# A change to a kernel

A Trainium2 kernel in Tile. Each change is traced through the code before it is run; then its result is given, and at the end why.

## The inputs

From the reference program:

~~~python
D_MODEL = 1024
BATCH = 1
SEQ = 1024
DEPTH = 1
GRID_W = 64
CTX_LEN = 256
D_HYENA = 512
HYENA_ORDER = 2
FILTER_EMB = 33
FILTER_WIDTH = 64
FILTER_TARGET = 1e-2
FAST_DECAY_PCT = 0.3
SLOW_DECAY_PCT = 1.5
N_HEADS = 4
HEAD_DIM = 64
D_ATTN = N_HEADS * 2 * HEAD_DIM
ROPE_BASE = 10000.0
Q_BLOCK = 128
D_FF = ((8 * D_MODEL + 3 * 256 - 1) // (3 * 256)) * 256
EPS = 1e-6
OFF_Q = (HYENA_ORDER + 1) * D_HYENA
OFF_K = OFF_Q + D_ATTN
OFF_V = OFF_K + D_ATTN
OFF_G = OFF_V + D_ATTN
N_COLS = OFF_G + 2 * D_MODEL
kernel_name = 'hybrid_hyena_diffattn_dit_block'
~~~

The reference program's inputs, by name, type and shape:

~~~text
x: float32 [1, 1024, 1024]
c: float32 [1, 1024]
ctx: float32 [1, 256, 1024]
c_ctx: float32 [1024]
w_ada: float32 [1, 1024, 6144]
b_ada: float32 [1, 6144]
g_mix_pre: float32 [1, 1024]
g_mix_post: float32 [1, 1024]
g_ffn_pre: float32 [1, 1024]
g_ffn_post: float32 [1, 1024]
w_in: float32 [1, 1024, 5120]
hy_conv_w: float32 [1, 3, 1536]
hy_conv_b: float32 [1, 1536]
hy_f_w1: float32 [1, 33, 64]
hy_f_b1: float32 [1, 64]
hy_f_w2: float32 [1, 64, 64]
hy_f_b2: float32 [1, 64]
hy_f_w3: float32 [1, 64, 2048]
hy_f_b3: float32 [1, 2048]
hy_f_freq: float32 [1, 64]
hy_bias: float32 [1, 2, 512]
lambda_q1: float32 [1, 64]
lambda_k1: float32 [1, 64]
lambda_q2: float32 [1, 64]
lambda_k2: float32 [1, 64]
att_subln_g: float32 [1, 128]
w_hy_up: float32 [1, 512, 1024]
w_att_up: float32 [1, 512, 1024]
w_out: float32 [1, 1024, 1024]
w_ffn_gate: float32 [1, 1024, 2816]
w_ffn_up: float32 [1, 1024, 2816]
w_ffn_down: float32 [1, 2816, 1024]
~~~

## The kernel

This version passes the check below. Parts that the changes do not touch are left out, as marked.

~~~python
import math
import numpy as np
import concourse.bass as bass
import concourse.tile as tile
from concourse import mybir
from concourse.masks import make_identity
F32 = mybir.dt.float32
F32R = mybir.dt.float32r
I32 = mybir.dt.int32
AF = mybir.ActivationFunctionType
ALU = mybir.AluOpType
AX = mybir.AxisListType
PSUM = bass.MemoryType.PSUM
DRAM = bass.MemoryType.DRAM
P = 128
L, D, C, DFF = 1024, 1024, 256, 2816
KD = D // P
NMIN = 40
NF = DFF // P
# ... lines 20 to 22 left out
NQUAD, NPAIR, NGEN = 4, 4, 8
# ... lines 24 to 27 left out
NHK, NUT = 3, 2
NKB = 3
NS, NTR = 3, 2
NHY = 6
FILL3 = ((10, 0), (1, 11), (2, 12), (3, 4, 5))
NGT = 16
NAB = 2
NGB = 12
UPO = (0, 0, 1, 1)
AP1 = 0
FCUT = (1, 0, 0, 0)
FCUT3 = (2, 2, 2, 0)
S0 = (0, 1, 4, 5)
S2 = (14, 16, 18, 20, 22)
S1 = (2, 4, 11, 13)
# ... lines 43 to 49 stand in the diff
MAGIC = 12582912.0
RSQ0 = float(0x5F375A00)
PI2_A = 6.28125
PI2_B = float(np.float32(2 * math.pi - 6.28125))
LAM_INIT = 0.8 - 0.6
V_BADA, V_GMPRE, V_GMPOST, V_GFPRE, V_GFPOST = 0, 48, 56, 64, 72
V_CW, V_CB, V_DB, V_SUB = 80, 116, 128, 136
NV = 137
def block_kernel(tc, xT, ctxT, cvec, cT, wada1, wada, vecs, lamv, dbias, zT, fw1, fw2, fv, fw3, decay, mfs, mis, rope,
                 win, wup, wout, wgate, wupf, wdown, outT):
    nc = tc.nc
# ... lines 61 to 73 stand in the diff
        (eng or V).tensor_tensor(out=out, in0=a, in1=b, op=op)
    def stt(out, a, s, b, op0, op1):
        V.scalar_tensor_tensor(out=out, in0=a, scalar=s, in1=b, op0=op0, op1=op1)
    def ts(out, a, s1, s2, op0, op1, eng=None):
        (eng or V).tensor_scalar(out=out, in0=a, scalar1=s1, scalar2=s2, op0=op0, op1=op1)
    def act(out, in_, func, bias=0.0, scale=1.0, **k):
        A.activation(out=out, in_=in_, func=func, bias=bias, scale=scale, **k)
    def f(ap):
        return ap.bitcast(F32)
    def rawdma(out, in_, eng=None):
        (eng or nc.sync).dma_start(out=f(out) if out.dtype == F32R else out,
                                   in_=f(in_) if in_.dtype == F32R else in_)
    import contextlib
    root = contextlib.ExitStack()
    def pool(name, bufs=1, side=None, **k):
        return tc.tile_pool(name=name, bufs=bufs, side=side, **k)
    cp = root.enter_context(pool("consts", side="left"))
    dp = root.enter_context(pool("scratch", space=DRAM))
    wp = root.enter_context(pool("wring", side="left"))
    ident = cp.tile([P, P], F32, name="ident")
    make_identity(nc, ident)
    ones = cp.tile([P, P], F32, name="ones")
    G.memset(ones, 1.0)
    vec = cp.tile([P, NV], F32, name="vec")
    nc.sync.dma_start(out=vec, in_=vecs)
    cols = cp.tile([P, 64], F32, name="cols")
    lamc = cp.tile([P, 4], F32, name="lamc")
    mcol = cp.tile([P, 48], F32, name="mcol")
    def wload_raw(src, nk=8):
        raw = wp.tile([P, nk * P], F32, tag="wraw", bufs=2, name="wraw")
        nc.sync.dma_start(out=raw if len(src.shape) == 2 else raw.rearrange("p (h q) -> p h q", h=2), in_=src)
        return raw
    def wload(src, nk=8, neng=None):
        return wsplit(wload_raw(src, nk), nk, neng)
    def wsplit(raw, nk=8, neng=None):
        hi = wp.tile([P, nk * P], F32R, tag="whi", bufs=2, name="whi")
        lo = wp.tile([P, nk * P], F32R, tag="wlo", bufs=2, name="wlo")
        A.copy(out=hi, in_=raw)
        tt(lo, raw, f(hi), ALU.subtract, neng or LO[0])
        return hi, lo
    def proj(ps, whi, wlo, xs, start=True, stop=True):
        n = len(xs)
        seq = [(whi, 0, k) for k in range(n)] + [(wlo, 0, k) for k in range(n)] + [(whi, 1, k) for k in range(n)]
        for i, (w, j, k) in enumerate(seq):
            T.matmul(out=ps, lhsT=w[:, k * P:(k + 1) * P], rhs=xs[k][j],
                     start=start and i == 0, stop=stop and i == len(seq) - 1)
    def silu_bc(dst, eng=None):
        (eng or nc.sync).dma_start(out=dst, in_=cvec.broadcast_to([P, D]))
        act(dst, dst, AF.Silu)
    def ada_tile(dstcol, sbc, j, tag_pool, nb=NWA):
        w = tag_pool.tile([P, D], F32, tag="wada", bufs=nb, name="wada_t")
        nc.sync.dma_start(out=w, in_=wada[j - 16])
        V.tensor_tensor_reduce(out=w, in0=w, in1=sbc, scale=1.0, scalar=vec[:, V_BADA + j:V_BADA + j + 1],
                               op0=ALU.mult, op1=ALU.add, accum_out=dstcol)
    def rsqrt_tail(r, m, q):
        ri = r.bitcast(I32)
        ts(ri, m.bitcast(I32), 1, None, ALU.logical_shift_right, ALU.bypass)
        ts(ri, ri, -1.0, RSQ0, ALU.mult, ALU.add)
        for _ in range(3):
            tt(q, r, m, ALU.mult)
            stt(q, q, -0.5, r, ALU.mult, ALU.mult)
            stt(r, q, 1.5, r, ALU.add, ALU.mult)
    def rstd_dg(pt, acc, n, dim, sp, tag, bufs, dtag="dg"):
        nb = n // P
        ss = pt.tile([P, 512], F32, tag=tag, bufs=bufs, name="ss")
        for b in range(nb):
            T.matmul(out=ss[:, b:b + 1], lhsT=acc[:, b * P:(b + 1) * P], rhs=ones[:, 0:1], start=True, stop=True)
        r = sp.tile([P, 4], F32, tag="rs", bufs=2, name="rs")
        m = sp.tile([P, 4], F32, tag="rs_m", bufs=2, name="rs_m")
        q = sp.tile([P, 4], F32, tag="rs_q", bufs=2, name="rs_q")
        ts(m[:, :nb], ss[:, :nb], 1.0 / dim, EPS, ALU.mult, ALU.add)
        rsqrt_tail(r[:, :nb], m[:, :nb], q[:, :nb])
        dg = sp.tile([P, n], F32, tag=dtag, bufs=1, name="dg")
        for b in range(nb):
            ts(dg[:, b * P:(b + 1) * P], ident, r[:, b:b + 1], None, ALU.mult, ALU.bypass)
        return dg
    def diag_bc(pt, dg, n, tag, bufs):
        bc = pt.tile([P, 512], F32, tag=tag, bufs=bufs, name="bc")
        T.matmul(out=bc[:, :n], lhsT=ones, rhs=dg, start=True, stop=True)
        return bc
    def rstd_bc(pt, acc, n, dim, sp, tag, bufs):
        return diag_bc(pt, rstd_dg(pt, acc, n, dim, sp, tag, bufs), n, tag, bufs)
    hstack = contextlib.ExitStack()
    hp = hstack.enter_context(pool("h", side="left"))
    h_hi = [None] * KD
    h_lo = [None] * KD
    kspec = [[dp.tile([P, 8, 512], F32, name=f"kspec{o}{c}") for c in range(2)] for o in range(2)]
    praw = [dp.tile([P, L], F32, name=f"praw{i}") for i in range(12)]
    graw = [dp.tile([P, L], F32, name=f"graw{i}") for i in range(16)]
    zs = [[dp.tile([P, L], F32R, name=f"zs{j}{i}") for i in range(4)] for j in range(2)]
    qs = [[dp.tile([P, L], F32R, name=f"qs{j}{i}") for i in range(4)] for j in range(2)]
    ks = [[dp.tile([P, L + C], F32R, name=f"ks{j}{i}") for i in range(4)] for j in range(2)]
    vs = [[dp.tile([P, 10, P], F32R, name=f"vs{j}{i}") for i in range(4)] for j in range(2)]
    ys = [dp.tile([P, L], F32, name=f"ys{i}") for i in range(4)]
    yn = [[dp.tile([P, L], F32R, name=f"yn{j}{i}") for i in range(3)] for j in range(2)]
    gstk = contextlib.ExitStack()
    gpl = gstk.enter_context(pool("gt", side="left"))
    pacc = gstk.enter_context(pool("pacc", bufs=2, side="right", space=PSUM))
    fstack = contextlib.ExitStack()
    fp = fstack.enter_context(pool("fft", side="right"))
    pf = fstack.enter_context(pool("pf", bufs=6, side="left", space=PSUM))
# ... lines 175 to 180 left out
    RE, IM = slice(0, 256), slice(256, 512)
    SLOT = {0: 0, 2: 1, 1: 2, 3: 3}
    def pm_i(out, a, b, sign):
        minus, plus = (ALU.subtract, ALU.add) if sign > 0 else (ALU.add, ALU.subtract)
# ... lines 185 to 188 left out
    def dft8_even(S, sign, out):
        t02, t13 = pair(), pair()
        tt(t02, S[:, 0::2], S[:, 1::2], ALU.add)
        tt(t13, S[:, 0::2], S[:, 1::2], ALU.subtract)
        tt(out[:, 0], t02[:, 0], t02[:, 1], ALU.add)
        tt(out[:, 1], t02[:, 0], t02[:, 1], ALU.subtract)
        pm_i(out[:, 2:4], t13[:, 0], t13[:, 1], sign)
    def dft8_odd(D, sign, out, d3neg=False):
        ab, U, Q = pair(), pair(), pair()
        tt(ab[:, 0], D[:, 2], D[:, 3], ALU.add if d3neg else ALU.subtract)
        tt(ab[:, 1], D[:, 2], D[:, 3], ALU.subtract if d3neg else ALU.add)
        pm_i(U, D[:, 0], D[:, 1], sign)
        pm_i(Q, ab[:, 0], ab[:, 1], sign)
        fl_ = lambda t: t.rearrange("p a b -> p (a b)")
        stt(fl_(out[:, 0:2]), fl_(Q), SQ, fl_(U), ALU.mult, ALU.add)
        stt(fl_(out[:, 2:4]), fl_(Q), -SQ, fl_(U), ALU.mult, ALU.add)
    def sd_from_psum(p0, p1, S, D, slot):
        xb = fp.tile([P, 512], F32, tag="xb", bufs=2, name="xb")
        A.copy(out=xb, in_=p1)
        tt(S[:, slot], p0, xb, ALU.add)
        tt(D[:, slot], p0, xb, ALU.subtract)
    def gscale(dst, gcol, sccol):
        ts(dst, sccol, 1.0, gcol, ALU.add, ALU.mult)
    fstk = contextlib.ExitStack()
    fl = fstk.enter_context(pool("filt", side="right"))
# ... lines 214 to 233 left out
        ap2 = [pacc.tile([P, 512], F32, tag="acc", name="ada_ps") for z in range(2)]
# ... lines 235 to 257 left out
    def sin_arg(ps, bcol):
        ys_ = fp.tile([P, 4, 512], F32, tag="quad", bufs=NQUAD, name="sy")
        y, kk = ys_[:, 0], ys_[:, 1]
# ... lines 261 to 267 left out
    ps = psf()
    for n in range(2):
        T.matmul(out=ps[n * 64:(n + 1) * 64, :], lhsT=w1, rhs=zt[:, n * 512:(n + 1) * 512], start=True, stop=True)
    act(hd1, sin_arg(ps, fvt[:, 0:1]), AF.Sin)
    ps = psf()
    for n in range(2):
        hs = slice(n * 64, (n + 1) * 64)
        T.matmul(out=ps[hs, :], lhsT=w2[hs, :], rhs=hd1[hs, :], start=True, stop=True)
# ... lines 276 to 278 left out
    A.copy(out=hd_hi, in_=hdf)
    tt(hd_lo, hdf, f(hd_hi), ALU.subtract)
    xk = []
    def load_x(ks):
        for k in ks:
            xk.append(hp.tile([P, L], F32, tag="hx", bufs=8, name="xk"))
            nc.sync.dma_start(out=xk[k], in_=xT[k])
    def matrices(dst, src, tile):
        d5 = dst.rearrange("p (j r) q m -> p j r (q m)", j=2)
        for r in (0, 2, 1, 3):
            raw = tile()
# ... lines 290 to 293 left out
        matrices(mf, mfs, lambda: wp.tile([P, 1024], F32, tag="wraw", bufs=2, name="mraw"))
# ... lines 295 to 298 left out
    def filter_spec(o, c):
# ... lines 300 to 305 left out
        A.copy(out=fh, in_=fr)
# ... lines 307 to 310 left out
        def make(r):
# ... lines 312 to 314 left out
            cs = slice(r * P, (r + 1) * P)
# ... lines 316 to 332 left out
        def sd(r, S, D):
            p0 = spec(r)
            p1 = spec(r + 4)
# ... lines 336 to 341 left out
    def x_stats():
        acc = fp.tile([P, L], F32, tag="quad", bufs=NQUAD, name="acc")
        act(acc, xk[0], AF.Square)
        for k in range(1, KD):
            sq = fp.tile([P, L], F32, tag="pair", bufs=NPAIR, name="sq")
# ... lines 347 to 354 left out
        for n in range(2):
            dg = gpl.tile([P, 512], F32, tag="gt", bufs=2, name="dg")
            for b in range(4):
                ts(dg[:, b * P:(b + 1) * P], ident, rq[:, 8 + n * 4 + b:9 + n * 4 + b], None, ALU.mult, ALU.bypass)
            bc = psf("bc")
            T.matmul(out=bc, lhsT=ones, rhs=dg, start=True, stop=True)
            bcs.append(bc)
    def x_scale(k):
        for n in range(2):
            sl = slice(n * 512, (n + 1) * 512)
# ... lines 365 to 369 left out
        A.copy(out=h_hi[k], in_=x)
# ... lines 371 to 404 left out
    def raw_tile(m, dst, ps_tile=None, gt_tile=None):
        whi, wlo = wload(win[m])
        for n in range(2):
            ps = ps_tile() if ps_tile else pacc.tile([P, 512], F32, tag="acc", name="ps")
# ... lines 409 to 412 left out
    start = dict(
        A=lambda: ada_ps.update({0: ada_rows(0)}), B=lambda: ada_ps.update({1: ada_rows(1)}),
# ... lines 415 to 417 left out
        G=lambda: [modulate(k) for k in range(4)], H=lambda: [modulate(k) for k in range(4, KD)],
# ... lines 419 to 428 left out
    def hyena_conv(m, dst):
        raw = yp.tile([P, L + 2], F32, tag="cv", bufs=1, name="cv")
# ... lines 431 to 435 left out
        act(dst, v(1), AF.Identity, bias=vec[:, V_CB + m:V_CB + m + 1], scale=w[1])
# ... lines 437 to 440 left out
    def fftconv(u, o, c, p, filler):
        by_r = lambda t: t.rearrange("p h (a r) -> p h r a", r=8)
        S, D_ = quad(), quad()
        for r in (0, 2, 1, 3):
            pt = psf()
# ... lines 446 to 460 left out
        def times_k(X, half):
            for b in range(2):
                kk = yp.tile([P, 2, 512], F32, tag="hk", bufs=NHK, name="kk")
# ... lines 464 to 499 left out
        H = quad()
# ... lines 501 to 504 left out
        H = quad()
# ... lines 506 to 509 left out
    def hyena_out(c, z):
        for h in range(2):
            hi = yp.tile([P, L], F32R, tag="hk", bufs=NHK, name="zhi")
            lo = yp.tile([P, L], F32R, tag="hk", bufs=NHK, name="zlo")
# ... lines 514 to 522 left out
    def raws(*ms):
        for m in ms:
            raw_tile(m, praw[m])
    tiles = [(m, praw[m]) for m in (2, 3, 6, 7, 8, 9, 10, 11)] + [(24 + j, graw[j]) for j in range(NGT)]
# ... lines 527 to 545 left out
    at = contextlib.ExitStack()
# ... lines 547 to 550 left out
    def pacc_tile(name="ps"):
        if pc:
            return pc[0].tile([P, 512], F32, tag="acc", name=name)
# ... lines 554 to 557 left out
        V.tensor_tensor_reduce(out=lamt[:, i * 128:i * 128 + 64], in0=lamt[:, i * 128:i * 128 + 64],
                               in1=lamt[:, i * 128 + 64:i * 128 + 128], scale=1.0, scalar=0.0,
                               op0=ALU.mult, op1=ALU.add, accum_out=lamc[:, i:i + 1])
# ... lines 561 to 568 left out
    def v_out(hd, vT, t0, nt):
        pt = pa.tile([P, 512], F32, tag="tr", bufs=NTR, name="pt")
# ... lines 571 to 574 left out
        A.copy(out=vh[:, :nt * P], in_=pt[:, :nt * P])
# ... lines 576 to 579 left out
        ps = pacc_tile()
# ... lines 581 to 583 left out
        A.copy(out=kh[:, :C], in_=ps[:, :C])
# ... lines 585 to 588 left out
        ps = pacc_tile()
        proj(ps[:, :C], whi, wlo, chx)
        vT = ap.tile([P, 512], F32, tag="raw", bufs=3, name="vT")
        A.copy(out=vT[:, :C], in_=ps[:, :C])
        v_out(hd, vT, 8, 2)
    def qk_tile(m, dst, ctx=None):
        whi, wlo = wload(win[m])
        for n in range(2):
            sl = slice(n * 512, (n + 1) * 512)
            ps = pacc_tile()
            proj(ps, whi, wlo, hx[n])
            sw = ap.tile([P, 512], F32, tag="raw", bufs=3, name="sw")
# ... lines 601 to 605 left out
            hi = ap.tile([P, 512], F32R, tag="hl", bufs=6, name="qhi")
            lo = ap.tile([P, 512], F32R, tag="hl", bufs=6, name="qlo")
# ... lines 608 to 613 left out
    def v_tile(hd, ctx=None):
        whi, wlo = wload(win[20 + hd])
# ... lines 616 to 618 left out
            vT = ap.tile([P, 512], F32, tag="raw", bufs=3, name="vT")
# ... lines 620 to 637 left out
    bc = rstd_bc(pa, csq[:, 0], C, D, xp, "tr", NTR)
# ... lines 639 to 643 left out
        A.copy(out=c_hi[:, k], in_=cx[:, k])
# ... lines 645 to 660 left out
    def load_head(hd):
        KS = []
        for i in range(2):
            KS.append(a2.tile([P, L + C], F32R, tag="KS", bufs=NKB, name="KS"))
            for j in range(2):
                rawdma(KS[i][j * 64:(j + 1) * 64], ks[j][hd][i * 64:(i + 1) * 64])
        VH = a2.tile([P, 10, P], F32R, tag="VH", bufs=NKB, name="VH")
        VL = a2.tile([P, 10, P], F32R, tag="VH", bufs=NKB, name="VL")
        rawdma(VH, vs[0][hd])
        rawdma(VL, vs[1][hd])
        return KS, VH, VL
    def attn_group(hd, hl, qg, mid):
        KS, VH, VL = hl
        Q = []
        for j in range(2):
            q = a2.tile([P, 2, 256], F32R, tag="Q", bufs=4, name="Q")
            src = qs[j][hd][:, qg * 256:(qg + 1) * 256].rearrange("(i d) t -> d i t", i=2)
            for z in range(2):
                rawdma(q[z * 64:(z + 1) * 64], src)
            Q.append(q)
        av = []
        for qt in range(2):
            st_ = a2.tile([P, 12], F32, tag="st", bufs=4, name="st_")
            pp = []
            for i in range(2):
                pr = a2.tile([P, L + C], F32, tag="P", bufs=NP, name="pr")
                prev = None
                for c, (c0, cn) in enumerate(((0, 512), (512, 512), (1024, 256))):
                    S = psS.tile([P, 512], F32, tag="S", bufs=NS, name="S")
                    for j in range(2):
                        T.matmul(out=S[:, :cn], lhsT=Q[j][:, i, qt * P:(qt + 1) * P],
                                 rhs=KS[i][:, c0:c0 + cn], start=j == 0, stop=j == 1)
                    mc = st_[:, 6 + 3 * i + c:7 + 3 * i + c]
                    V.tensor_scalar(out=pr[:, c0:c0 + cn], in0=S[:, :cn], scalar1=-0.125, scalar2=prev,
                                    op0=ALU.mult, op1=ALU.min, accum_out=mc)
                    prev = mc
                act(pr, pr, AF.Exp, bias=prev, scale=-1.0, accum_out=st_[:, 2 + i:3 + i])
                pp.append(pr)
            V.reciprocal(out=st_[:, 4:6], in_=st_[:, 2:4])
            tt(st_[:, 5:6], st_[:, 5:6], neglam, ALU.mult)
            act(pp[1], pp[1], AF.Copy, scale=st_[:, 5:6])
            stt(pp[0], pp[0], st_[:, 4:5], pp[1], ALU.mult, ALU.add)
            av.append(pp[0])
# ... lines 704 to 706 left out
        for kp in range(5):
            pt = pa.tile([P, 512], F32, tag="tr", bufs=NTR, name="pt")
            for b in range(2):
                for qt in range(2):
                    kt = 2 * kp + b
                    T.transpose(out=pt[:, b * 256 + qt * P:b * 256 + (qt + 1) * P],
                                in_=av[qt][:, kt * P:(kt + 1) * P], identity=ident)
            ah = a2.tile([P, 512], F32R, tag="ah", bufs=2, name="ah")
            al = a2.tile([P, 512], F32R, tag="al", bufs=3, name="al")
            A.copy(out=ah, in_=pt)
            tt(al, pt, f(ah), ALU.subtract)
            for b in range(2):
                kt = 2 * kp + b
                xs = slice(b * 256, (b + 1) * 256)
                T.matmul(out=pv[:, :256], lhsT=VH[:, kt], rhs=ah[:, xs], start=kt == 0, stop=False)
                T.matmul(out=pv[:, :256], lhsT=VL[:, kt], rhs=ah[:, xs], start=False, stop=False)
                T.matmul(out=pv[:, :256], lhsT=VH[:, kt], rhs=al[:, xs], start=False, stop=kt == 9)
        ov = a2.tile([P, 256], F32, tag="ov", bufs=2, name="ov")
        A.copy(out=ov, in_=pv[:, :256])
        nc.sync.dma_start(out=ys[hd][:, qg * 256:(qg + 1) * 256], in_=ov)
        sq = a2.tile([P, 256], F32, tag="osq", bufs=1, name="osq")
        act(sq, pv[:, :256], AF.Square)
        for qt in range(2):
            T.matmul(out=pv[:, 256 + qt:257 + qt], lhsT=sq[:, qt * P:(qt + 1) * P], rhs=ones[:, 0:1],
                     start=True, stop=True)
        c0 = hd * 8 + qg * 2
        V.tensor_copy(out=ssall[:, c0:c0 + 2], in_=pv[:, 256:258])
    ms_ = contextlib.ExitStack()
    left = {}
    def open_mix():
        hstack.close()
        zp = ms_.enter_context(pool("zmix", side="left"))
# ... lines 739 to 741 left out
        zq = left["zs"].enter_context(pool("zq", side="left"))
        left["z"] = [[zq.tile([P, L], F32R, name=f"z{j}{i}") for i in range(4)] for j in range(2)]
        for j in range(2):
            for i in range(4):
                rawdma(left["z"][j][i], zs[j][i])
    def up_tile(m, b, src, acc_pool):
        whi, wlo = wload(wup[m][:, b * 512:(b + 1) * 512], 4)
        mix = left["mix"][m]
        for n in range(2):
            sl = slice(n * 512, (n + 1) * 512)
            g = []
            for j in range(2 * b):
                g.append(left["gp"].tile([P, 512], F32, tag="g", bufs=NGB, name="g"))
                nc.sync.dma_start(out=g[j], in_=graw[j * 8 + m][:, sl])
            ps = acc_pool()
            proj(ps, whi, wlo, [(src[0][k][:, sl], src[1][k][:, sl]) for k in range(4)])
            yield n, sl, g, ps, mix
    def hy_up(m, acc_pool):
        for n, sl, g, ps, mix in up_tile(m, 0, left["z"], acc_pool):
            A.copy(out=mix[:, sl], in_=ps)
    def y_rstd(hd, pool_):
        cs = slice(hd * 8, hd * 8 + 8)
        w = pool_.tile([P, 24], F32, tag="yrs", bufs=2, name="yrs")
        ts(w[:, 0:8], ssall[:, cs], 1.0 / P, EPS, ALU.mult, ALU.add)
        rsqrt_tail(w[:, 8:16], w[:, 0:8], w[:, 16:24])
        ts(rs[:, cs], w[:, 8:16], 1.0 - LAM_INIT, None, ALU.mult, ALU.bypass)
    def y_scale(hd, n, yr, dg, bcp):
        for b in range(4):
            c0 = hd * 8 + n * 4 + b
            ts(dg[:, b * P:(b + 1) * P], ident, rs[:, c0:c0 + 1], None, ALU.mult, ALU.bypass)
        T.matmul(out=bcp, lhsT=ones, rhs=dg, start=True, stop=True)
        stt(yr, yr, vec[:, V_SUB:V_SUB + 1], bcp, ALU.mult, ALU.mult)
    def y_norm(hd):
        y_rstd(hd, a2)
        for n in range(2):
            sl = slice(n * 512, (n + 1) * 512)
            yr = ap.tile([P, 512], F32, tag="raw", bufs=3, name="yr")
            nc.sync.dma_start(out=yr, in_=ys[hd][:, sl])
            dg = ap.tile([P, 512], F32, tag="t1", bufs=2, name="dg")
            y_scale(hd, n, yr, dg, pacc_tile())
            hi = ap.tile([P, 512], F32R, tag="hl", bufs=6, name="yhi")
            lo = ap.tile([P, 512], F32R, tag="hl", bufs=6, name="ylo")
            A.copy(out=hi, in_=yr)
            tt(lo, yr, f(hi), ALU.subtract)
            rawdma(yn[0][hd][:, sl], hi)
            rawdma(yn[1][hd][:, sl], lo)
    rs = cp.tile([P, 32], F32, name="rs32")
# ... lines 789 to 791 left out
    for j in range(NGT, 16):
        gt_tile = lambda: ap.tile([P, 512], F32, tag="raw", bufs=3, name="gt")
        fill[(j - NGT) % 3].append(lambda j=j: raw_tile(24 + j, graw[j], pacc_tile, gt_tile))
    LO[0] = G
# ... lines 796 to 803 left out
            parts = [[(lambda q=q: hy_up(q, pacc_tile)) if q < 8 else (lambda q=q: y_norm(q - 10)) for q in qs_]
                     for qs_ in FILL3]
        for qg in range(4):
            fs = parts[qg]
            cut = FCUT3[qg] if hd == NH - 1 else FCUT[qg]
            attn_group(hd, hl, qg, fs[:cut])
            for fn in fs[cut:]:
                fn()
    y_rstd(NH - 1, cp)
    at.close()
    LO[0] = V
    mx = contextlib.ExitStack()
# ... lines 816 to 822 stand in the diff
    yr = mp.tile([P, L], F32, name="yr")
    nc.sync.dma_start(out=yr, in_=ys[NH - 1])
    for hd in range(NH - 1):
        for j in range(2):
            rawdma(yt_[j][hd], yn[j][hd])
    for n in range(2):
        dg = mp.tile([P, 512], F32, tag="dg", bufs=2, name="dg")
        sl = slice(n * 512, (n + 1) * 512)
        y_scale(NH - 1, n, yr[:, sl], dg, pacc2("bcp"))
    A.copy(out=yt_[0][NH - 1], in_=yr)
    tt(yt_[1][NH - 1], yr, f(yt_[0][NH - 1]), ALU.subtract)
    for m in range(NHY, 8):
        hy_up(m, pacc2)
# ... lines 836 to 838 left out
    left["gp"] = yst.enter_context(pool("gates", side="right"))
    def att_up(m):
        for n, sl, g, ps, mix in up_tile(m, 1, yt_, pacc2):
            act(g[0], g[0], AF.Sigmoid)
            act(g[1], g[1], AF.Sigmoid)
            tt(mix[:, sl], mix[:, sl], g[0], ALU.mult)
            tt(g[1], g[1], ps, ALU.mult)
            tt(mix[:, sl], mix[:, sl], g[1], ALU.add)
            A.copy(out=mixh[m][:, sl], in_=mix[:, sl])
            tt(mixl[m][:, sl], mix[:, sl], f(mixh[m][:, sl]), ALU.subtract)
            yield
    for m in range(0, 8, 2):
        ups = [att_up(m), att_up(m + 1)]
        for i in UPO if m == 6 else (0, 0, 1, 1):
            next(ups[i])
# ... lines 854 to 860 stand in the diff
    sc3 = mp.tile([P, D], F32, name="sc3")
    silu_bc(sc3)
    jobs = list(range(16 + NA1, 48))
    def xc(name):
        return rt.tile([P, 512], F32, tag="xc", bufs=16, name=name)
    def split_tile(pool_, tag, bufs):
        return [pool_.tile([P, 512], F32R, tag=tag, bufs=bufs, name=tag) for _ in range(2)]
    def sq_acc(accq, src, first, sp_, tag="sqt", eng=V):
        if first:
            act(accq, src, AF.Square)
        else:
            s = sp_.tile([P, 512], F32, tag=tag, bufs=SQB if tag == "sqt" else 1, name="sqt")
            act(s, src, AF.Square)
            tt(accq, accq, s, ALU.add, eng)
    def post_norm(bc, outs, gcol, x_in, after):
        for k in range(KD):
# ... lines 877 to 884 stand in the diff
        A.copy(out=pair_[0], in_=src)
        tt(pair_[1], src, f(pair_[0]), ALU.subtract, eng)
    om_of = [None, None]
    accq_of = [None, None]
# ... lines 889 to 905 stand in the diff
            if n == 0:
                X0[k] = split_tile(rt, "hfa", 16)
                act(X0[k][0], xh[n][k], AF.Identity, bias=sh)
                stt(X0[k][1], xh[n][k], sh, f(X0[k][0]), ALU.add, ALU.subtract)
            else:
                act(xh[n][k], xh[n][k], AF.Identity, bias=sh)
        yield
    for n in range(2):
        sl = slice(n * 512, (n + 1) * 512)
        accq_of[n] = accq = mp.tile([P, 512], F32, tag="accq", bufs=2, name="accq")
        for k in range(KD):
            nc.sync.dma_start(out=xh[n][k], in_=xT[k][:, sl])
        late = []
        om_of[n] = om = []
        for m in range(8):
            whi, wlo = wload(wout[m])
            ps = bank()
            proj(ps, whi, wlo, [(mixh[k][:, sl], mixl[k][:, sl]) for k in range(8)])
            sq_acc(accq, ps, m == 0, mp)
            late.append(ps)
            if n == 1 and m in S0:
                next(mid)
            if n == 0 or m >= S0[3]:
                for q in late:
                    o = mp.tile([P, 512], F32, tag="om", bufs=8, name="om")
                    A.copy(out=o, in_=q)
                    om.append(o)
                late = []
            for j in jobs[:NA2 if n == 0 else 1]:
                ada_tile(cols[:, j:j + 1], sc3, j, mp, NWB)
            jobs = jobs[NA2 if n == 0 else 1:]
        if n == 0:
            mid = between(0)
            tt(mcol[:, 16:24], vec[:, V_GMPOST:V_GMPOST + 8], cols[:, 16:24], ALU.mult)
            stt(mcol[:, 24:32], cols[:, 32:40], 1.0, vec[:, V_GFPRE:V_GFPRE + 8], ALU.add, ALU.mult)
        else:
            tt(mcol[:, 32:40], vec[:, V_GFPOST:V_GFPOST + 8], cols[:, 40:48], ALU.mult)
    mx.close()
    ff = contextlib.ExitStack()
    gp = ff.enter_context(pool("ffn", side="right"))
    NH2 = NF // 2
    class Sets:
        n = 0
        def add(self, src, eng=None):
            c = slice(self.n % 2 * 512, self.n % 2 * 512 + 512)
            if self.n % 2 == 0:
                self.t = [wp.tile([P, 1024], F32R, tag=t, bufs=2, name=t) for t in ("whi", "wlo")]
            self.n += 1
            hi, lo = self.t[0][:, c], self.t[1][:, c]
            A.copy(out=hi, in_=src)
            tt(lo, src, f(hi), ALU.subtract, eng or V)
            return hi, lo
    sets = Sets()
    def product(ps, w, xs):
        seq = [(0, 0, k) for k in range(4)] + [(0, 1, k) for k in range(4)] + [(1, 0, k) for k in range(4)]
        for i, (a, b, k) in enumerate(seq):
            T.matmul(out=ps, lhsT=w[a][:, k * P:(k + 1) * P], rhs=xs[k][b],
                     start=i == 0, stop=i == 11)
# ... lines 964 to 979 stand in the diff
    def fin11(j, b):
# ... lines 981 to 994 stand in the diff
            pr = split_tile(pool_, tag, bufs)
            split_to(pr, src[k], engs[k % len(engs)])
            out.append(pr)
        return out
    def combine(dst, a, b):
        for k in range(4):
            tt(dst[k], a[k], b[k], ALU.subtract)
    XT = {1: X0[0:4], 2: X0[4:8]}
    fcp = []
    def combos():
        B11, B21, B12, B22 = xh[0][0:4], xh[0][4:8], xh[1][0:4], xh[1][4:8]
        for k in range(4):
            act(B11[k], B11[k], AF.Identity, bias=cols[:, 24 + k:25 + k])
        combine(B11, B12, B11)
        XT[5] = operand(gp, "hfb", 16, B11, CE[0])
        yield
        combine(B12, B22, B12)
        XT[7] = operand(gp, "hfb", 16, B12, CE[1])
        yield
        XT[3] = operand(fc, "hfc", 24, B22, CE[2])
        yield
        combine(B22, B22, B11)
        XT[6] = operand(fc, "hfc", 24, B22, CE[3])
        yield
        for k in range(4):
            act(B21[k], B21[k], AF.Identity, bias=cols[:, 28 + k:29 + k])
        combine(B21, B21, B22)
# ... lines 1022 to 1036 stand in the diff
        tt(A21, A11, A21, ALU.subtract)
# ... lines 1038 to 1051 stand in the diff
            wset[g] = sets.add(src[j][p], SE[p % len(SE)] if g >= nhead else HSE)
# ... lines 1053 to 1088 stand in the diff
    for g in range(LA):
        need(g)
    for g, (j, p) in enumerate(flat):
        if g in S1:
            next(mid)
            if g == S1[3]:
                ws_.close()
                fc = ff.enter_context(pool("ffc", side="left"))
                RA, RB, RC = (rt, "hfa", 16), (gp, "hfb", 16), (fc, "hfc", 24)
                mix = combos()
        if g in S2:
            next(mix)
        if g < nhead and p == 2 and j + 2 < NHS:
            src[j + 2] = prep(j + 2, True)
        if g == nhead - LA:
            src[0] = prep(0)
        if g >= nhead and p == 7 and j + 1 < NJ:
# ... lines 1106 to 1112 stand in the diff
            keep[p] = xc("kp") if j < NHS else gp.tile([P, 512], F32, tag="p1", bufs=NHS, name="kp")
            A.copy(out=keep[p], in_=b)
        elif p == 2:
            fin11(j, b)
        elif p == 3:
            b3 = b
        elif p == 6:
            u2 = p1.pop(j)
            tt(u2, u2, b, ALU.add)
            tt(keep[5], keep[5], u2, ALU.add)
            tt(u2, u2, keep[7], ALU.add)
            tt(keep[7], keep[7], keep[5], ALU.add)
            out_block(j, 3, keep[7])
            tt(keep[5], keep[5], b3, ALU.add)
            out_block(j, 1, keep[5])
# ... lines 1128 to 1185 stand in the diff
    root.close()
def f32r(v):
    b = v.astype(np.float32).view(np.uint32)
    return ((b + 0x7FF + ((b >> 12) & 1)) & np.uint32(0xFFFFF000)).view(np.float32)
def _constants():
    t = np.linspace(0.0, 1.0, L, dtype=np.float32)
    w = (np.float32(2.0 * math.pi / L) * np.arange(L, dtype=np.float32))[:, None]
    fr = np.linspace(1e-4, 15, 16, dtype=np.float32)[None, :]
    z = np.concatenate([t[:, None], np.cos(fr * w), -np.sin(fr * w)], axis=-1).astype(np.float32)
    perm = (8 * np.arange(128)[None, :] + np.arange(8)[:, None]).reshape(-1)
    zT = np.ascontiguousarray(z[perm].T)
    deltas = np.abs(np.linspace(math.log(1e-2) / 1.5, math.log(1e-2) / 0.3, 512, dtype=np.float32))
# ... lines 1198 to 1202 left out
    for r in range(8):
        th = 2 * np.pi * np.outer(8 * a + r, a + 0.5) / 2048
        mf[r, :, 0], mf[r, :, 1] = np.cos(th), -np.sin(th)
        mi[r, :, 0], mi[r, :, 1] = np.cos(th.T) / 1024, -np.sin(th.T) / 1024
    def halves(m):
        m = m.reshape(2, 4, 128, 256)
        hi = f32r(m)
        return np.ascontiguousarray(np.stack([hi, f32r(m - hi)], axis=3).transpose(1, 2, 0, 3, 4)).reshape(4, 128, 1024)
# ... lines 1211 to 1221 left out
def _layout(i):
    c = np.ascontiguousarray
    cat = np.concatenate
    def colv(v):
        return v.reshape(-1, P).T
# ... lines 1227 to 1230 left out
    a["xT"] = c(i["x"][0].T).reshape(KD, P, L)
    a["ctxT"] = c(i["ctx"][0].T.reshape(KD, P, C).transpose(1, 0, 2))
    a["cvec"] = i["c"].reshape(1, D)
    a["cT"] = c(np.stack([colv(i["c"]), colv(i["c_ctx"])], axis=2))
    a["wada1"] = c(i["w_ada"][0][:, :2048].reshape(KD, P, 2, 2, 512).transpose(3, 0, 1, 2, 4)).reshape(2, KD, P, D)
    a["wada"] = c(i["w_ada"][0][:, 2048:].T).reshape(32, P, D)
# ... lines 1237 to 1248 left out
    a["wdown"] = mtiles(i["w_ffn_down"][0])
    return a
_ARGS = ["xT", "ctxT", "cvec", "cT", "wada1", "wada", "vecs", "lamv", "dbias", "zT", "fw1", "fw2", "fv", "fw3", "decay", "mfs", "mis", "rope",
         "win", "wup", "wout", "wgate", "wupf", "wdown"]
def kernel(**inputs):
# ... lines 1254 to 1259 left out
    for name in _ARGS:
        arr = np.ascontiguousarray(vals[name])
        arrays[name] = arr
        args.append(nc.dram_tensor(name, arr.shape, mybir.dt.from_np(arr.dtype), kind="ExternalInput").ap())
    out = nc.dram_tensor("outT", (KD, P, L), F32, kind="ExternalOutput").ap()
# ... lines 1265 to 1267 left out
    o = r.results[0]["outT"].reshape(D, L)
    return np.ascontiguousarray(o.T).reshape(1, L, D)
~~~

## The check

Each version is built for the chip and then run in the instruction-level simulator with its race detector on. The run must end, and the outputs must be finite and agree with the reference within bounds. A version can fail by a data race, a semaphore race, a deadlock, NaN or inf, wrong values, a read of memory that it has not written, or a refusal by the build. The simulator fills memory that was never written with NaN and refuses most reads of bytes that still belong to an earlier tile. Tile gives a tile its slot at its first write; tiles of one tag take their slots in the order in which the code first writes them, while other ready work may be reordered; a deadlock over slots is found when the kernel is built.

## Change 1, to the kernel above

~~~diff
--- before.py
+++ after.py
@@ -43,7 +43,6 @@
 NHS = 12
 NC11 = 3
 LA = 1
-DR = 1
 SQB = 3
 EPS = 1e-6
 SQ = math.sqrt(0.5)
@@ -61,13 +60,9 @@
     V, A, G, T = nc.vector, nc.scalar, nc.gpsimd, nc.tensor
     HSE = V
     LO = [V]
-    FE = ((V, V, G, V) * 2, (G, V, G, V, V, G, V, V))
     CE = ((V,), (V,), (V,), (V,), (V,))
     SE = (V,)
     QE = (V,)
-    DAE = V
-    DE = {p: (V,) for p in range(1, 8)}
-    AE = (V,)
     M2ENG = V
     RENG, RLENG = V, G
     def tt(out, a, b, op, eng=None):
@@ -816,7 +811,7 @@
     mk = mx.enter_context(pool("mixkeep", side="right"))
     yst = contextlib.ExitStack()
     mp = yst.enter_context(pool("mix", side="right"))
-    pacc = root.enter_context(pool("pacc2", bufs=8, space=PSUM))
+    pacc = root.enter_context(pool("pacc2", bufs=6, space=PSUM))
     def pacc2(name="ps"):
         return pacc.tile([P, 512], F32, tag="acc", name=name)
     yt_ = [[mp.tile([P, L], F32R, name=f"y{j}{i}") for i in range(4)] for j in range(2)]
@@ -854,7 +849,7 @@
     yst.close()
     ms_.close()
     def bank(name="ps"):
-        return pacc.tile([P, 512], F32, tag="acc", bufs=8, name=name)
+        return pacc.tile([P, 512], F32, tag="acc", bufs=6, name=name)
     rt = root.enter_context(pool("tail", side="left"))
     ws_ = contextlib.ExitStack()
     mp = ws_.enter_context(pool("out", side="left"))
@@ -877,8 +872,8 @@
             stt(outs[k], outs[k], mcol[:, gcol + k:gcol + k + 1], bc, ALU.mult, ALU.mult)
             tt(outs[k], outs[k], x_in[k], ALU.add)
             after(k)
-    x2d = [dp.tile([P, L], F32, name=f"x2d{k}") for k in range(KD)]
-    ad = [dp.tile([P, L], F32, name=f"ad{m}") for m in range(NF)]
+    x2d = dp.tile([P, KD, L], F32, name="x2d")
+    ad = [[dp.tile([P, L], F32R, name=f"ad{j}{m}") for m in range(NF)] for j in range(2)]
     xh = [[xc("xh") for k in range(KD)] for n in range(2)]
     X0 = [None] * KD
     def split_to(pair_, src, eng):
@@ -889,17 +884,17 @@
     def between(n):
         sl = slice(n * 512, (n + 1) * 512)
         om = om_of[n]
-        dg = rstd_dg(pacc, accq_of[n], 512, D, mp, "acc", 8)
+        dg = rstd_dg(pacc, accq_of[n], 512, D, mp, "acc", 6)
         yield
         acc2 = mp.tile([P, 512], F32, tag="accq", bufs=2, name="accq")
         def after(k):
             sq_acc(acc2, om[k], k == 0, mp, eng=QE[k % len(QE)])
-            nc.sync.dma_start(out=x2d[k][:, sl], in_=om[k])
-        post_norm(diag_bc(pacc, dg, 512, "acc", 8), om, 16, xh[n], after)
+            nc.sync.dma_start(out=x2d[:, k, sl], in_=om[k])
+        post_norm(diag_bc(pacc, dg, 512, "acc", 6), om, 16, xh[n], after)
         yield
-        dg = rstd_dg(pacc, acc2, 512, D, mp, "acc", 8)
+        dg = rstd_dg(pacc, acc2, 512, D, mp, "acc", 6)
         yield
-        bc = diag_bc(pacc, dg, 512, "acc", 8)
+        bc = diag_bc(pacc, dg, 512, "acc", 6)
         for k in range(KD):
             stt(xh[n][k], om[k], mcol[:, 24 + k:25 + k], bc, ALU.mult, ALU.mult)
             sh = cols[:, 24 + k:25 + k]
@@ -964,16 +959,27 @@
     wgu = (wgate, wupf)
     p1 = {}
     c11 = {}
-    STD = (8, 9, 10, 19, 20, 21)
+    KS2 = []
+    for i in range(0, NH2 - 1, 2):
+        KS2 += [(i, i + 1), (i + NH2, i + NH2 + 1)]
+    KS2.append((NH2 - 1, NF - 1))
     A_of = [{}, {}]
-    def std_weights(m):
-        return wload_raw(wdown[m].rearrange("p (h q) -> p h q", h=2)[:, :, 8 * P:11 * P], 6)
-    def std_load(q):
-        n, k = q // 6, STD[q % 6]
-        raw = xc("araw")
-        nc.sync.dma_start(out=raw, in_=ad[k][:, n * 512:(n + 1) * 512])
-        A_of[n][k] = split_tile(*(RA if q < 4 else RB))
-        split_to(A_of[n][k], raw, AE[q % len(AE)])
+    def down_load(n, i):
+        if n == 0:
+            ring = (rt, "xc", 16) if i < 8 else (gp, "hfb", 16) if i < 16 else (rt, "hfa", 16)
+        else:
+            ring = (rt, "hfa", 16) if i < 2 else (fc, "hfc", 24) if i < 14 else (rt, "xc", 16)
+        A_of[n][i] = split_tile(*ring)
+        for j in range(2):
+            rawdma(A_of[n][i][j], ad[j][KS2[i // 2][i % 2]][:, n * 512:(n + 1) * 512])
+    def hidden(g, t, k, sl):
+        tt(g, g, t, ALU.mult)
+        hi = t.bitcast(F32R)
+        A.copy(out=hi, in_=g)
+        lo = g.bitcast(F32R)
+        tt(lo, g, f(hi), ALU.subtract)
+        rawdma(ad[0][k][:, sl], hi)
+        rawdma(ad[1][k][:, sl], lo)
     def keep1(j, b):
         p1[j] = gp.tile([P, 512], F32, tag="p1", bufs=NHS, name="p1")
         A.copy(out=p1[j], in_=b)
@@ -981,14 +987,11 @@
         i, mat = j // 2, j % 2
         c = gp.tile([P, 512], F32, tag="c11", bufs=NC11, name="c11")
         tt(c, p1[j], b, ALU.add)
-        if j >= NF:
-            nc.sync.dma_start(out=dacc[(j - NF) // 4][(j - NF) % 4][:, 0:512], in_=c)
-        elif mat == 0:
+        if mat == 0:
             c11[i] = c
             act(c, c, AF.Silu)
         else:
-            tt(c11[i], c11[i], c, ALU.mult)
-            nc.sync.dma_start(out=ad[i][:, 0:512], in_=c11[i])
+            hidden(c11[i], c, i, slice(0, 512))
     def operand(pool_, tag, bufs, src, engs):
         out = []
         for k in range(4):
@@ -1022,15 +1025,10 @@
         XT[4] = operand(fc, "hfc", 24, B21, CE[4])
         yield
     def prep(j, head=False):
-        if j < NF:
-            r0 = wload_raw(wgu[j % 2][j // 2])
-            if head:
-                return {1: r0[:, 0:512], 2: r0[:, 512:1024]}
-            r1 = wload_raw(wgu[j % 2][j // 2 + NH2])
-        else:
-            c, o = divmod(j - NF, 4)
-            r0, r1 = [wload_raw(wdown[m].rearrange("p (h q) -> p h q", h=2)[:, :, c * 512:(c + 1) * 512])
-                      for m in (o, o + 4)]
+        r0 = wload_raw(wgu[j % 2][j // 2])
+        if head:
+            return {1: r0[:, 0:512], 2: r0[:, 512:1024]}
+        r1 = wload_raw(wgu[j % 2][j // 2 + NH2])
         A11, A12, A21, A22 = r0[:, 0:512], r0[:, 512:1024], r1[:, 0:512], r1[:, 512:1024]
         s1, s2, s4 = [fc.tile([P, 512], F32, tag=f"s{q}", bufs=1, name=f"s{q}") for q in (1, 2, 4)]
         tt(s1, A21, A22, ALU.add)
@@ -1038,14 +1036,12 @@
         tt(s2, s1, A11, ALU.subtract)
         tt(s4, A12, s2, ALU.subtract)
         return {1: A11, 5: s1, 7: A21, 6: s2, 2: A12, 3: s4, 4: A22}
-    NJ = NF + 8
+    NJ = NF
     order = (1, 5, 7, 2, 3, 6, 4)
     flat = [(2 * i + q, p) for i in range(NHS // 2) for p in (1, 2) for q in range(2)]
     nhead = len(flat)
     flat += [(j, p) for j in range(NJ) for p in (order if j >= NHS else order[1:3] + order[4:])]
     src, wset, keep, blk = {}, {}, {}, {}
-    dacc = [[dp.tile([P, L], F32, name=f"dacc{c}{m}") for m in range(8)] for c in range(2)]
-    XD = {}
     def need(g):
         if g < len(flat):
             j, p = flat[g]
@@ -1053,36 +1049,24 @@
     def out_block(j, q, t):
         i, mat = j // 2, j % 2
         sl = slice(q % 2 * 512, q % 2 * 512 + 512)
-        if j >= NF:
-            c, o = divmod(j - NF, 4)
-            nc.sync.dma_start(out=dacc[c][o + 4 * (q // 2)][:, sl], in_=t)
-        elif mat == 0:
+        if mat == 0:
             act(t, t, AF.Silu)
             blk[i, q] = t
         else:
-            g = blk.pop((i, q))
-            tt(g, g, t, ALU.mult)
-            nc.sync.dma_start(out=ad[i + NH2 * (q // 2)][:, sl], in_=g)
-    def down_raws(c):
-        R = {}
-        for q in range(4):
-            R[q] = []
-            for k in range(4):
-                R[q].append(xc("araw"))
-                nc.sync.dma_start(out=R[q][k], in_=ad[NH2 * (q // 2) + 4 * c + k][:, q % 2 * 512:q % 2 * 512 + 512])
-        return R
-    def down_set(p, R):
-        B11, B12, B21, B22 = [R[q] for q in range(4)]
-        if p == 5:
-            combine(B11, B12, B11)
-        elif p == 7:
-            combine(B12, B22, B12)
-        elif p == 6:
-            combine(B11, B22, B11)
-        elif p == 4:
-            combine(B21, B21, B11)
-        raw = {1: B11, 5: B11, 7: B12, 2: B21, 3: B22, 6: B11, 4: B21}[p]
-        return operand(*{1: RA, 2: RA, 5: RB, 7: RB}.get(p, RC), raw, DE[p])
+            hidden(blk.pop((i, q)), t, i + NH2 * (q // 2), sl)
+    pieces = [(n, z, q) for n in range(2) for z in range(2) for q in range(NH2)]
+    raws, wdn = {}, {}
+    def down_raw(t):
+        if t < len(pieces):
+            n, z, q = pieces[t]
+            raws[t] = wp.tile([P, 1024], F32, tag="wraw", bufs=2, name="wraw")
+            dst = raws[t].rearrange("p (m k c) -> p m k c", m=4, k=2)
+            for kk, k in enumerate(KS2[q]):
+                nc.sync.dma_start(out=dst[:, :, kk],
+                                  in_=wdown[4 * z:4 * z + 4, :, k * P:(k + 1) * P].rearrange("m p c -> p m c"))
+    def down_split(t):
+        if t < len(pieces):
+            wdn[t] = [v.rearrange("p (m k c) -> p k m c", m=4, k=2) for v in wsplit(raws.pop(t))]
     mid = between(1)
     for j in range(2):
         src[j] = prep(j, True)
@@ -1106,7 +1090,7 @@
             src[j + 1] = prep(j + 1)
         need(g + LA)
         b = bank("pj")
-        product(b, wset.pop(g), XT[p] if j < NF else XD[(j - NF) // 4][p])
+        product(b, wset.pop(g), XT[p])
         if p == 1:
             keep1(j, b)
         elif p in (5, 7):
@@ -1128,58 +1112,93 @@
         else:
             tt(u2, u2, b, ALU.add)
             out_block(j, 2, u2)
-        if (j, p) in ((NF - 2, DR), (NF + 2, DR)):
-            R = down_raws(max(0, (j - NF) // 4 + 1))
-        if j in (NF - 1, NF + 3):
-            XD.setdefault((j - NF + 1) // 4, {})[p] = down_set(p, R)
-        if (j, p) == (NJ - 1, 6):
-            dpre = [std_weights(m) for m in range(2)]
-        if (j, p) == (NJ - 1, 4):
-            dpre = [wsplit(r, 6) for r in dpre]
-        if j == NJ - 1 and p in (1, 5, 7):
-            for z in (0, 4, 8):
-                if p == {0: 1, 4: 5, 8: 7}[z]:
-                    for q in range(z, z + 4):
-                        std_load(q)
-    def final(n, om, x2, accq):
-        sl = slice(n * 512, (n + 1) * 512)
-        dg = rstd_dg(pacc, accq, 512, D, fc, "acc", 8, "s4")
+        if 14 <= j < 18 and p in (5, 2):
+            down_load(0, 2 * (j - 14) + (p == 2))
+        if j == NF - 1 and p == 3:
+            for i in range(8, 16):
+                down_load(0, i)
+    ssq = cp.tile([P, 64], F32, name="ssq")
+    gbc = [fc.tile([P, 512], F32, tag=f"s{q}", bufs=1, name="gbc") for q in (1, 2)]
+    om = {}
+    def down_gain():
+        for z in range(2):
+            dg = fc.tile([P, 512], F32, tag="s4", bufs=1, name="dg")
+            for k in range(4):
+                ts(dg[:, k * P:(k + 1) * P], ident, mcol[:, 32 + 4 * z + k:33 + 4 * z + k], None, ALU.mult, ALU.bypass)
+            A.copy(out=gbc[z], in_=diag_bc(pacc, dg, 512, "tr", 2))
+    def final(n, last):
+        s0, s1, m, r, q = [ssq[:, 32 * n + 4 * i:32 * n + 4 * i + 4] for i in range(5)]
+        tt(m, s0, s1, ALU.add)
+        ts(m, m, 1.0 / D, EPS, ALU.mult, ALU.add)
+        rsqrt_tail(r, m, q)
+        dg = fc.tile([P, 512], F32, tag="s4", bufs=1, name="dg")
+        for b in range(4):
+            ts(dg[:, b * P:(b + 1) * P], ident, r[:, b:b + 1], None, ALU.mult, ALU.bypass)
         yield
-        bc = diag_bc(pacc, dg, 512, "acc", 8)
-        for k in range(KD):
-            stt(om[k], om[k], mcol[:, 32 + k:33 + k], bc, ALU.mult, ALU.mult)
-            tt(om[k], om[k], x2[k], ALU.add, FE[n][k])
-            nc.sync.dma_start(out=outT[k][:, sl], in_=om[k])
-        yield
+        for b in range(4):
+            cs = slice(n * 512 + b * P, n * 512 + (b + 1) * P)
+            for z in range(2):
+                pt = bank("pt") if last else pacc.tile([P, 512], F32, tag="tr", bufs=2, name="pt")
+                for k in range(4):
+                    T.matmul(out=pt[:, k * P:(k + 1) * P], lhsT=om[n, b, z][:, k * P:(k + 1) * P],
+                             rhs=dg[:, b * P:(b + 1) * P], start=True, stop=True)
+                x2 = x2t[n, b, z]
+                tt(x2, x2, pt, ALU.add)
+                nc.sync.dma_start(out=outT[4 * z:4 * z + 4, :, cs].rearrange("k p c -> p k c"),
+                                  in_=x2.rearrange("p (k c) -> p k c", k=4))
+            yield
+    x2t = {}
+    def load_x2(n):
+        for b in range(4):
+            for z in range(2):
+                x2t[n, b, z] = gp.tile([P, 512], F32, tag="hfb", bufs=16, name="x2")
+                nc.sync.dma_start(out=x2t[n, b, z].rearrange("p (k c) -> p k c", k=4),
+                                  in_=x2d[:, 4 * z:4 * z + 4, n * 512 + b * P:n * 512 + (b + 1) * P])
+    for t in range(2):
+        down_raw(t)
+    down_split(0)
+    for i in range(16, 20):
+        down_load(0, i)
     done = iter(())
-    late = []
-    for n in range(2):
-        sl = slice(n * 512, (n + 1) * 512)
-        om, x2 = [], []
-        accq = gp.tile([P, 512], F32, tag="c11", bufs=NC11, name="accq")
-        for m in range(8):
-            d0, d1 = [gp.tile([P, 512], F32, tag="p1", bufs=NHS, name="dacc_t") for _ in range(2)]
-            nc.sync.dma_start(out=d0, in_=dacc[0][m][:, sl])
-            nc.sync.dma_start(out=d1, in_=dacc[1][m][:, sl])
-            whi, wlo = dpre.pop(0) if dpre else wsplit(std_weights(m), 6)
-            tt(d0, d0, d1, ALU.add, DAE)
-            ps = bank()
-            proj(ps, whi, wlo, [A_of[n][k] for k in STD])
-            if n == 1 and m < 2:
+    for t, (n, z, q) in enumerate(pieces):
+        down_raw(t + 2)
+        down_split(t + 1)
+        if q == 0:
+            acc = [bank() for b in range(4)]
+        w = wdn.pop(t)
+        steps = [(kk, i) for i in range(3) for kk in range(2)]
+        steps = [(b, *u) for b in range(4) for u in steps] if q == NH2 - 1 else [(b, *u) for u in steps for b in range(4)]
+        for b, kk, i in steps:
+            T.matmul(out=acc[b].rearrange("p (m c) -> p m c", m=4),
+                     lhsT=A_of[n][2 * q + kk][i == 1][:, b * P:(b + 1) * P], rhs=w[i == 2][:, kk],
+                     start=q == 0 and (kk, i) == (0, 0), stop=q == NH2 - 1 and (kk, i) == (1, 2))
+        if n == 0 and z == 0:
+            if q == 1:
+                for i in range(20, 22):
+                    down_load(0, i)
+                down_gain()
+            elif 2 <= q < 9:
+                for i in range(2):
+                    down_load(1, 2 * (q - 2) + i)
+        if n == 0 and z == 1 and 5 <= q < 9:
+            for i in range(2):
+                down_load(1, 14 + 2 * (q - 5) + i)
+        if n == 1 and z == 0:
+            if q == 0:
+                load_x2(0)
                 next(done)
-            late.append((m, ps, d0))
-            if n == 0 or m > 0:
-                for mm, q, d in late:
-                    o = xc("om")
-                    tt(o, q, d, ALU.add)
-                    sq_acc(accq, o, mm == 0, fc, "s2")
-                    om.append(o)
-                late = []
-            if m == 4:
-                for k in range(KD):
-                    x2.append(xc("x2"))
-                    nc.sync.dma_start(out=x2[k], in_=x2d[k][:, sl])
-        done = final(n, om, x2, accq)
+            elif q in (3, 4, 5, 6):
+                next(done)
+            elif q == 8:
+                load_x2(1)
+        if q == NH2 - 1:
+            for b in range(4):
+                sq = gp.tile([P, 512], F32, tag="c11", bufs=NC11, name="sq")
+                act(sq, acc[b], AF.Square, accum_out=ssq[:, 32 * n + 4 * z + b:32 * n + 4 * z + b + 1])
+                om[n, b, z] = gp.tile([P, 512], F32, tag="p1", bufs=NHS, name="om")
+                tt(om[n, b, z], acc[b], gbc[z], ALU.mult)
+            if z == 1:
+                done = final(n, n == 1)
     for _ in done:
         pass
     ff.close()
~~~

### Trace

1. The diff in order.
   - Constants: `DR`, `FE`, `DAE`, `DE`, `AE` go. `S0`, `S1`, `S2`, `NHS` and `NC11` stay.
   - `pacc2`, `bank` and the `rstd_dg`/`diag_bc` calls in `between`: tag "acc" falls from 8 slots to 6.
   - DRAM: `x2d` becomes one [P, KD, L] tile; `ad` becomes F32R hi/lo pairs.
   - `hidden` replaces the product and store in `fin11` and `out_block`; `KS2` and `down_load` replace the `std_*` helpers.
   - `prep`, `NJ`, `product`: the j >= NF cases, `dacc` and `XD` go.
   - The down projection is rewritten: lhsT is activations, rhs is weights, 4 accumulators, PSUM tag "tr" with 2 slots, and new `final`, `load_x2`, `down_gain`.

2. PSUM total. Tag "acc" has 6 slots of [P, 512] F32, 2 KiB each, one bank per slot. Tag "tr" has 2. The sum is 8 banks of 8, so space closes. What remains is whether every stretch of code using "acc" can live with 6.

3. First users: `y_scale`, then `hy_up` and `att_up`, with `pacc2`. Each `ps` is read by a copy or a multiply before the next generator step needs more. `att_up` keeps one `ps` per half, two generators at a time, so at most a few banks are live. This closes.

4. Output projection, n = 0. Each `ps` is appended to `late`. The test `if n == 0 or m >= S0[3]` holds at once, so `A.copy(out=o, in_=q)` empties the bank in the same trip. The eight `o` tiles fill tag "om", bufs=8, and all stay live as `om_of[0]`. At the end `mid = between(0)`.

5. Output projection, n = 1. `S0 = (0, 1, 4, 5)`, so `next(mid)` runs at m = 0, 1, 4, 5. The copies run only from m >= 5, and in the code they stand after `next(mid)`. First writes of tag "acc" therefore come in this order:
   - m=0: ps0, then ss (in `rstd_dg`).
   - m=1: ps1, then bc (first `diag_bc`, for `post_norm`).
   - m=2, 3: ps2, ps3.
   - m=4: ps4, then ss' (second `rstd_dg`).
   - m=5: ps5, then bc' (the second `diag_bc`).
   - Only then the copies of ps0 to ps5 into "om".

6. Slots by count. ss is freed once `ts(m[:, :nb], ss[:, :nb], ...)` has read it. bc is freed after the eight `stt` of `post_norm`. At ss' the live tiles are ps0 to ps4 plus ss': 6 of 6, which fits. ps5 then waits for the read of ss' and takes its slot. Now ps0 to ps5 hold all 6 slots, and bc' is the seventh tile. Under the old count of 8 it had room.

7. Can any of ps0 to ps5 be freed before bc'? Each is read by `sq_acc` and by `A.copy(out=o, in_=q)`. The copy is an accessor, so the slot is held until it has run. The copy does not read bc', and other ready work may be reordered, so the question is whether the copy can run ahead of the `diag_bc` matmul. Its destination is `o = mp.tile([P, 512], F32, tag="om", bufs=8, name="om")`, the ninth tile of an 8-slot tag. It needs one of the eight `om_of[0]` tiles to be released.

8. When are the `om_of[0]` tiles released? In `between(0)` their last reader is `stt(xh[n][k], om[k], mcol[:, 24 + k:25 + k], bc, ALU.mult, ALU.mult)`, in the stage entered at m = 5. That instruction reads bc'. All eight k are in that loop and none has an earlier last reader. The chain is:
   - bc' waits for a slot held by ps0 to ps5.
   - ps0 waits for its copy.
   - The copy waits for an "om" slot.
   - That slot waits for the `stt` that reads bc'.
   The circle closes.

9. Could bc' be written before ps5 and take the slot of ss'? Tiles of one tag are first written in code order, and `proj(ps, ...)` at m = 5 precedes `next(mid)`. ps5 has no dependency on `between`: it needs `mixh`, `mixl` and weights from the wring. So ps5 takes the sixth slot. The "tr" slots are no escape, because this `diag_bc` passes `"acc", 6`. The circle stands on every schedule.

10. `between(1)` in the FFN loop. By then the eight n = 1 banks have been copied to "om". ss and bc interleave with single `bank("pj")` tiles, each evacuated, so 6 suffice there.

11. `hidden`. `tt(g, g, t, ALU.mult)`, then hi written over `t`, then lo = g - hi in place over `g`. These are same-size bitcasts, elementwise at equal addresses. Both go out through `rawdma` to `ad[0]` and `ad[1]`, which are F32R. `down_load` reads the same tiles under the same names, and `KS2` gives 5*2 + 1 = 11 pairs covering 22 rows, equal to `NF`. Loads i = 0 to 7 during j = 14 to 17 touch rows 0 to 3 and 11 to 14, that is j up to 7, already emitted.

12. The new matmul. lhsT is [P, 128] F32R, rhs is `w[i == 2][:, kk]`, [P, 4, 128] F32R, and the output is 512 fp32 in one bank. Four accumulators lie in four separate banks. The Trainium skill's PSUM page says that a first-flag matmul clears the written bits of its own bank and written quadrants; with one group per bank no other group loses its sum. Start falls on (q=0, kk=0, i=0) and stop on (q=10, kk=1, i=2), each first or last for its b.

13. Down loop banks. Four `acc` per (n, z). The next z takes 2 free slots, then waits for the `act` and `tt` reads of the former four, which write tags "c11" (3 slots) and "p1" (12). om for n = 0 holds 8 of "p1"; the 4 of (1, 0) make 12, and those of n = 0 are released by `final(0)` at q = 3 to 6. For n = 1 `final` uses `bank("pt")` after the accumulators are read. No circle is seen here.

14. `ssq` slices. Writes at 32n + 4z + b fill s0 and s1; `final` writes m, r, q up to column 32n + 20, at most 52 of 64. `x2d[:, k, sl]` is written by `between` and read by `load_x2` with the same layout. These close.

15. Weighing. Steps 5 to 9 give a cycle over slots that holds on every schedule: seven "acc" tiles are needed at m = 5 of the second half, with six available, and the draining copies depend on the seventh. It is met while the build allocates slots, before any data moves. No illegal operand was found that would stop tracing earlier. The forecast is a deadlock found at the build.

Verdict before the run: it deadlocks (chance of passing: 4 in 100).

### Result

The version deadlocked.

~~~text
DeadlockException: Deadlock detected!
Tile om_9438 (needed by I-9439, InstTensorCopy from kernel.py::926) is waiting for a slot of tag 'om' (without tag= or offset=, a tile's tag is its name) of pool 'out' (bufs=8); all of that tag's slots are held by om_8791, om_8830, om_8869, om_8908, om_8947, om_8986, om_9025, om_9064.
Tile bc_9396 (needed by I-9397, InstMatmult from kernel.py::147) is waiting for a slot of tag 'acc' of pool 'pacc2' (bufs=6); all of that tag's slots are held by ps_9086, ps_9146, ps_9232, ps_9269, ps_9306, ps_9368.
Tile whi_9540 (needed by I-9542, InstTensorCopy from kernel.py::950) is waiting for a slot of tag 'whi' (without tag= or offset=, a tile's tag is its name) of pool 'wring' (bufs=2); all of that tag's slots are held by whi_9455, whi_9494.
Tile wraw_9605 (needed by I-9606, InstDMACopy from kernel.py::99) is waiting for a slot of tag 'wraw' (without tag= or offset=, a tile's tag is its name) of pool 'wring' (bufs=2); all of that tag's slots are held by wraw_9536, wraw_9538.
If the tiles on a line above must be live at the same time, raise bufs= for their tag or give some of them another tag.
  line 1284, in kernel: with tile.TileContext(nc) as tc:
~~~

## Trying a fix

Steps 5 to 9 found this fault. The message's bc_9396 is their second `diag_bc` tile, the six ps tiles from ps_9086 to ps_9368 fill "acc", and om_9438 waits on the eight "om" tiles. While that bc takes one of the six "acc" slots, a repair must write it with at most five projection banks undrained.

~~~diff
--- before.py
+++ after.py
@@ -38,5 +38,5 @@
 FCUT = (1, 0, 0, 0)
 FCUT3 = (2, 2, 2, 0)
-S0 = (0, 1, 4, 5)
+S0 = (0, 1, 3, 4)
 S2 = (14, 16, 18, 20, 22)
 S1 = (2, 4, 11, 13)
~~~

At m = 3 four ps tiles and the second ss need five slots. At m = 4 ps0 to ps4 and bc need six, which is the count; its reads release the "om" slots, and the copies now begin at m = 4. All four stages still run, and the modulation columns they read are ready after n = 0. No pool grows. The remaining risk is a fault in the rewritten down projection, such as an operand rule or a slot order, that the deadlock hid. Chance of passing: 82 in 100.

The patched version passed the check.

The run confirms that six "acc" slots suffice once the four `between` stages run at m = 0, 1, 3 and 4, and that the rewritten down projection passes; the patched version was not run on a chip. The patch cures the fault and keeps the whole change. It gives up the later placement of the last two stages. Another place to mend is `between`, whose calls could pass `"tr", 2`; no run tested that.

## Why change 1 failed

The rule is that of the check: a tile gets its slot at its first write, and tiles of one tag are first written in code order, so a tile cannot pass older ones that hold every slot. A circle of such waits is a deadlock found at the build. The code and the message decide it; no skill page is needed. Before change 1 the schedule was the same, but 8 slots covered six `ps` plus `bc`.

On a chip. The build stops while the instructions are being ordered, so no program exists and nothing reaches a chip.

The trace in hindsight. The forecast was right, and steps 5 to 9 decided it; they hold. Recounted: 6 + 2 = 8 banks, 5 × 2 + 1 = 11 pairs, and `ssq` columns up to 51 of 64 agree with the code. The failing run settles the slot circle, and the build stopped before anything of steps 10 to 14 ran. The patched version carries the same FFN and down projection and passed, so the check found no fault in them. No step of the finding rested on left-out lines.

To carry over. When a change lowers `bufs` of a tag, count the tiles of that tag live at each first write in code order, here the six held in `late` plus the one `between` needs, and check whether the instructions that free them wait, through their operands or, as here, through another full tag, on the tile that cannot get a slot.
